# A change to a kernel

A Trainium2 kernel in Tile for eight cores. Each change is traced through the code before it is run; then its result is given, and at the end why.

## The inputs

From the reference program:

~~~python
D_MODEL = 2048
BATCH = 1
SEQ = 256
DEPTH = 1
N_MIXERS = 2
N_A = (DEPTH + N_MIXERS - 1) // N_MIXERS
N_B = DEPTH // N_MIXERS
HEAD_DIM = 64
N_MAPS = D_MODEL // HEAD_DIM
DA_HEADS = N_MAPS // 2
DA_VDIM = 2 * HEAD_DIM
SW_Q_HEADS = N_MAPS
SW_KV_HEADS = 4
SW_WINDOW = 128
BLOCK = 128
NUM_BUCKETS = 32
MAX_DISTANCE = 128
D_FF = 5632
CONV_WIDTH = 3
EPS = 1e-6
kernel_name = "hybrid_diffattn_swa_sink_convffn"
_drawn_inputs = setup_float32
def setup_float32(seed: int = 0) -> dict:
    key = jax.random.key(0)
    ks = jax.random.split(key, 23)
    def nrm(k, shape, scale):
        return jax.random.normal(k, shape, jnp.float32) * scale
    da_w = 2 * DA_HEADS * 2 * HEAD_DIM + DA_HEADS * DA_VDIM
    sw_w = (SW_Q_HEADS + 2 * SW_KV_HEADS) * HEAD_DIM
    return {
        "x": nrm(ks[0], (BATCH, SEQ, D_MODEL), 1.0),
        "rel_table": nrm(ks[1], (NUM_BUCKETS, N_MAPS), 0.5),
        "attn_norm_g": 1.0 + nrm(ks[2], (DEPTH, D_MODEL), 0.02),
        "ffn_norm_g": 1.0 + nrm(ks[3], (DEPTH, D_MODEL), 0.02),
        "da_w_qkv": nrm(ks[4], (N_A, D_MODEL, da_w), D_MODEL ** -0.5),
        "da_w_o": nrm(ks[5], (N_A, DA_HEADS * DA_VDIM, D_MODEL), (DA_HEADS * DA_VDIM) ** -0.5),
        "da_q_gain": 1.0 + nrm(ks[6], (N_A, HEAD_DIM), 0.02),
        "da_k_gain": 1.0 + nrm(ks[7], (N_A, HEAD_DIM), 0.02),
        "da_lam_q1": nrm(ks[8], (N_A, HEAD_DIM), 0.1),
        "da_lam_k1": nrm(ks[9], (N_A, HEAD_DIM), 0.1),
        "da_lam_q2": nrm(ks[10], (N_A, HEAD_DIM), 0.1),
        "da_lam_k2": nrm(ks[11], (N_A, HEAD_DIM), 0.1),
        "da_sub_gain": 1.0 + nrm(ks[12], (N_A, DA_VDIM), 0.02),
        "sw_w_qkv": nrm(ks[13], (N_B, D_MODEL, sw_w), D_MODEL ** -0.5),
        "sw_w_o": nrm(ks[14], (N_B, SW_Q_HEADS * HEAD_DIM, D_MODEL), (SW_Q_HEADS * HEAD_DIM) ** -0.5),
        "sw_q_gain": 1.0 + nrm(ks[15], (N_B, HEAD_DIM), 0.02),
        "sw_k_gain": 1.0 + nrm(ks[16], (N_B, HEAD_DIM), 0.02),
        "sw_sinks": nrm(ks[17], (N_B, SW_Q_HEADS), 1.0),
        "ffn_w_in": nrm(ks[18], (DEPTH, D_MODEL, 2 * D_FF), D_MODEL ** -0.5),
        "ffn_conv_w": nrm(ks[19], (DEPTH, CONV_WIDTH, 2 * D_FF), CONV_WIDTH ** -0.5),
        "ffn_conv_b": nrm(ks[20], (DEPTH, 2 * D_FF), 0.02),
        "ffn_w_out": nrm(ks[21], (DEPTH, D_FF, D_MODEL), D_FF ** -0.5),
    }
def setup_float32(seed=0):
    import zlib
    import numpy as np
    out = dict(_drawn_inputs(seed))
    spreads = {}
    factors = {'ffn_norm_g': 4.816,
     'da_q_gain': 3.904,
     'da_k_gain': 4.201,
     'da_lam_k1': 8.0,
     'da_lam_q2': 8.0,
     'da_sub_gain': 4.448,
     'ffn_conv_b': 4.697}
    for name, (base, spread) in spreads.items():
        noise = np.random.default_rng([zlib.crc32(name.encode()), seed]).standard_normal(out[name].shape)
        drawn = base * np.exp(spread * noise) if base else spread * noise
        out[name] = __import__('jax').numpy.asarray(drawn.astype(out[name].dtype))
    for name, factor in factors.items():
        out[name] = (out[name] * factor).astype(out[name].dtype)
    return out
def setup_inputs():
    return {k: jnp.asarray(v).astype(jnp.bfloat16) for k, v in setup_float32(0).items()}
~~~

## The kernel

This version passes the check below.

~~~python
import numpy as np
import ml_dtypes
import concourse.bass as bass
import concourse.tile as tile
from concourse import mybir
BF = mybir.dt.bfloat16
F32 = mybir.dt.float32
F16 = mybir.dt.float16
ACTF = mybir.ActivationFunctionType
ALU = mybir.AluOpType
AX = mybir.AxisListType
EPS = 1e-6
LAM_INIT = 0.2
GROUPS = [list(range(8))]
OUTSTANDING = 5
def input_shard_spec():
    ax = ("core_a", "core_b", "hbm")
    return {
        "rel_table": (None, ax),
        "ffn_norm_g": (None, ax),
        "da_w_o": (None, None, ax),
        "ffn_w_out": (None, None, ax),
    }
def _onehot_rev():
    d = 255 - np.arange(256)
    df = np.maximum(d, 1).astype(np.float32)
    large = 16 + (np.log(df / np.float32(16)) / np.float32(np.log(8.0)) * np.float32(16)).astype(np.int32)
    b = np.where(d < 16, d, np.minimum(large, 31))
    oh = np.zeros((32, 256), np.float32)
    oh[b, np.arange(256)] = 1.0
    return oh.astype(ml_dtypes.bfloat16)
def kernel(tc, ins, outs):
    nc = tc.nc
    out = outs[0]
    x = ins["x"]
    wqkv = ins["da_w_qkv"]
    w_in = ins["ffn_w_in"]
    act = nc.scalar.activation
    mm = nc.tensor.matmul
    SYNC = mybir.DependencyInfo(mybir.DependencyClass.Sync, mybir.DependencyReason.DATA)
    from contextlib import ExitStack
    with ExitStack() as es:
        sb = es.enter_context(tc.sbuf_pool(name="sb", bufs=1))
        wk2 = es.enter_context(tc.sbuf_pool(name="wk2", bufs=2))
        wp = es.enter_context(tc.sbuf_pool(name="wp", bufs=3))
        psz = es.enter_context(tc.psum_pool(name="psz", bufs=1))
        ps = es.enter_context(tc.psum_pool(name="ps", bufs=7))
        def bank(shape, dtype, name):
            return ps.tile(shape, dtype, name=name, tag="m")
        o_0 = [sb.tile([128, 8, 128], BF, name=f"o_0{h}") for h in range(2)]
        h_0 = [sb.tile([128, 8, 128], BF, name=f"h_0{cb}") for cb in range(2)]
        o_1 = sb.tile([128, 8, 2, 128], BF, name="o_1")
        h_1 = sb.tile([128, 8, 2, 128], BF, name="h_1")
        ssq_all = [sb.tile([8, 128], F32, name=f"ssq_all{t}") for t in range(2)]
        a_all = [[sb.tile([128, 8, 128], BF, name=f"a_all{j}_{t}") for t in range(2)] for j in range(5)]
        a_half = [sb.tile([128, 4, 128], BF, name=f"a_half_{t}") for t in range(2)]
        FIN = ((0, 0, 256), (1, 0, 192), (1, 192, 256))
        fin = [sb.tile([128, 8, 256], BF, name=f"fin{t}") for t in range(2)]
        landing = [fin[t][:, :, c0:c1] for t, c0, c1 in FIN]
        shared = [*o_0, o_1, *h_0, h_1, *ssq_all, *[b for a in a_all for b in a], *a_half]
        cc = es.enter_context(
            tc.collective(replica_groups=GROUPS, sems=len(shared) + len(FIN), shared_outs=[t[:] for t in shared] + [t[:] for t in fin])
        )
        sem_of = {id(t): s for t, s in zip(shared, cc.sems)}
        def gather_ap(s, dst, src, pattern="R p f -> S p R f", **kw):
            inc = cc.remote_dma_broadcast_einops(dst, src, remote_sem=s, repeat=pattern, **kw)
            cc.wait_inc(s, inc, acquire=[dst])
        def gather(dst, src, *args, **kw):
            gather_ap(sem_of[id(dst)], dst[:], src, *args, **kw)
        def gather2(dst, src):
            gather(dst, src, "R p b f -> S p R b f")
        es.enter_context(tc.manual_schedule(engines={mybir.EngineType.PE, mybir.EngineType.SP, mybir.EngineType.Activation, mybir.EngineType.DVE}))
        ones = sb.tile([128, 256], BF, name="ones")
        nc.vector.memset(ones[:], 1.0)
        ident = sb.tile([128, 128], BF, name="ident")
        nc.gpsimd.memset(ident[:], 0.0)
        nc.gpsimd.affine_select(out=ident[:], in_=ident[:], compare_op=ALU.not_equal, fill=1.0, base=0, pattern=[[-1, 128]], channel_multiplier=1)
        anti = sb.tile([128, 128], BF, name="anti")
        nc.gpsimd.memset(anti[:], 0.0)
        nc.gpsimd.affine_select(out=anti[:], in_=anti[:], compare_op=ALU.not_equal, fill=1.0, base=-127, pattern=[[1, 128]], channel_multiplier=1)
        rows1 = sb.tile([32, 128], BF, name="rows1")
        nc.vector.memset(rows1[:], 0.0)
        zt = psz.tile([128, 512], F32, name="zt", tag="z")
        def warm(n, cols=256):
            for _ in range(n):
                mm(zt[:, 0:cols], lhsT=ones[:, 0:128], rhs=ones[:, 0:cols], start=True, stop=True)
        nc.scalar.dma_start(out=rows1[0:16, :], in_=ins["attn_norm_g"][0, :].rearrange("(k p) -> k p", p=128))
        rel_sb = sb.tile([32, 4], BF, name="rel_sb")
        nc.scalar.dma_start(out=rel_sb[:], in_=ins["rel_table"][:, :])
        oh_d = nc.inline_tensor(_onehot_rev(), name="onehot_rev")
        oh = sb.tile([32, 256], BF, name="oh")
        nc.scalar.dma_start(out=oh[:], in_=oh_d[:, :])
        nc.scalar.preload_act_table_set("natural_log_exp_and_others")
        stream = []
        gate = []
        def load(dst, src):
            d = nc.sync.dma_start(out=dst, in_=src)
            if len(stream) >= OUTSTANDING:
                tc.add_manual_dep(d.ins, stream[-OUTSTANDING].ins.name, SYNC, reason="pace the weight stream")
            for g in gate:
                tc.add_manual_dep(d.ins, g.ins.name, SYNC, reason="leave the DMA engines to the exchange")
            stream.append(d)
        x_sb = [sb.tile([128, 2048], BF, name=f"x{t}") for t in range(2)]
        wq_sb, wk_sb, wv_sb = [wp.tile([128, 16, 256], BF, name=n, tag="w") for n in ("wq", "wk", "wv")]
        def load_x(t, hf):
            load(x_sb[t][:, hf * 1024:(hf + 1) * 1024], x[0, t * 128:(t + 1) * 128, hf * 1024:(hf + 1) * 1024])
        load_x(0, 0)
        load_x(0, 1)
        pid = nc.sync.partition_id()
        def load_w(w_sb, base, cs=range(4)):
            for c in cs:
                load(
                    w_sb[:, c * 4:(c + 1) * 4, :],
                    wqkv[0, c * 512:(c + 1) * 512, bass.ds(pid * 256 + base, 256)].rearrange("(k p) n -> p k n", p=128),
                )
        gr_d = nc.dram_tensor("gr_scratch", [4, 384], BF)
        gr_sb = sb.tile([4, 384], BF, name="gr_sb")
        btoe = sb.tile([128, 4, 256], BF, name="btoe")
        xs = sb.tile([128, 2, 256], BF, name="xs")
        wo_sb = sb.tile([128, 16, 256], BF, name="wo")
        wo_v = ins["da_w_o"][0].rearrange("(k p) n -> p k n", p=128)
        winA = sb.tile([128, 16, 512], BF, name="winA")
        winB = sb.tile([128, 16, 896], BF, name="winB")
        winH = sb.tile([128, 16, 128], BF, name="winH")
        w_in_v = w_in[0].rearrange("(k p) n -> p k n", p=128)
        wout_t = [wp.tile([128, 16, 256], BF, name=f"wout{j}", tag="w") for j in range(3)]
        wout_sb = [wout_t[j // 2][:, (j % 2) * 8:(j % 2) * 8 + 8, :] for j in range(5)]
        wouth_sb = wout_t[2][:, 8:12, :]
        w_out_v = ins["ffn_w_out"][0].rearrange("(r c) n -> c r n", c=704)
        def weights():
            for c in range(4):
                yield wo_sb[:, c * 4:(c + 1) * 4, :], wo_v[:, c * 4:(c + 1) * 4, :]
            for w_sb, off, n, width in ((winA, 0, 4, 256), (winB, 256, 2, 448)):
                for k in range(0, 16, n):
                    for g in range(2):
                        yield w_sb[:, k:k + n, g * width:(g + 1) * width], w_in_v[:, k:k + n, bass.ds(pid * 704 + g * 5632 + off, width)]
            for j in range(5):
                for q in range(2):
                    yield wout_sb[j][:, q * 4:(q + 1) * 4], w_out_v[j * 128:(j + 1) * 128, q * 4:(q + 1) * 4]
                    if j < 4:
                        r = j * 2 + q
                        yield wouth_sb[r * 16:(r + 1) * 16], ins["ffn_w_out"][0, r * 704 + 640:(r + 1) * 704].rearrange("(a p) n -> p a n", a=4)
        rest = weights()
        def load_next(n):
            for _, (dst, src) in zip(range(n), rest):
                load(dst, src)
        load_w(wq_sb, 0)
        rows1b = sb.tile([32, 128], BF, name="rows1b")
        nc.gpsimd.memset(rows1b[:], 0.0)
        for k, nm in ((0, "da_q_gain"), (1, "da_k_gain")):
            nc.gpsimd.dma_start(out=rows1b[k:k + 1, :].rearrange("o (t d) -> o t d", t=2), in_=ins[nm][0:1, :].unsqueeze(1).broadcast_to([1, 2, 64]))
        nc.gpsimd.dma_start(out=rows1b[2:3, :], in_=ins["da_sub_gain"][0:1, :])
        nc.gpsimd.dma_start(out=rows1b[3:5, :], in_=ins["ffn_norm_g"][0, :].rearrange("(k p) -> k p", p=128))
        lam_in = sb.tile([1, 4, 64], BF, name="lam_in")
        for k, nm in enumerate(("da_lam_q1", "da_lam_k1", "da_lam_q2", "da_lam_k2")):
            nc.gpsimd.dma_start(out=lam_in[:, k, :], in_=ins[nm][0:1, :])
        gpid = nc.gpsimd.partition_id()
        rows2 = sb.tile([64, 128], BF, name="rows2")
        nc.vector.memset(rows2[:], 0.0)
        cw, cb_ = ins["ffn_conv_w"], ins["ffn_conv_b"]
        for g in range(2):
            for tap in range(3):
                nc.gpsimd.dma_start(out=rows2[g * 20 + tap * 5: g * 20 + tap * 5 + 5, :], in_=cw[0, tap, bass.ds(gpid * 704 + g * 5632, 640)].rearrange("(j c) -> j c", c=128))
            nc.gpsimd.dma_start(out=rows2[g * 20 + 15:g * 20 + 20, :], in_=cb_[0, bass.ds(gpid * 704 + g * 5632, 640)].rearrange("(j c) -> j c", c=128))
            nc.gpsimd.dma_start(out=rows2[40:43, g * 64:(g + 1) * 64], in_=cw[0, :, bass.ds(gpid * 704 + g * 5632 + 640, 64)])
            nc.gpsimd.dma_start(out=rows2[43:44, g * 64:(g + 1) * 64], in_=cb_[0:1, bass.ds(gpid * 704 + g * 5632 + 640, 64)])
        bones = sb.tile([128, 128], BF, name="bones")
        nc.vector.memset(bones[:], 0.0)
        nc.vector.memset(bones[0:64, 0:64], 1.0 / 64)
        nc.vector.memset(bones[64:128, 64:128], 1.0 / 64)
        ones_f = sb.tile([8, 128], F32, name="ones_f")
        nc.vector.memset(ones_f[:], 1.0)
        eps_t = sb.tile([128, 2], F32, name="eps_t")
        nc.vector.memset(eps_t[:, 0:1], EPS)
        nc.vector.memset(eps_t[:, 1:2], EPS * EPS)
        nc.vector.memset(gr_sb[:], -1e30)
        ones_1 = sb.tile([1, 128], F32, name="ones_1")
        nc.vector.memset(ones_1[:], 1.0)
        conv_in = [sb.tile([128, 258], BF, name=f"conv_in{i}") for i in range(11)]
        for t_ in conv_in:
            nc.vector.memset(t_[:, 0:2], 0.0)
        cols1 = sb.tile([128, 32], F32, name="cols1")
        xT = [sb.tile([128, 16, 128], BF, name=f"xT{t}") for t in range(2)]
        scr = sb.tile([128, 1024], BF, name="scr")
        ssq4 = sb.tile([128, 2, 2], F32, name="ssq4")
        msx = sb.tile([128, 2], F32, name="msx")
        rx = sb.tile([128, 2], F32, name="rx")
        emx = sb.tile([128, 2, 128], BF, name="emx")
        def x_tr(t, c):
            pt = bank([128, 4, 128], BF, "pt")
            for k in range(4):
                nc.tensor.transpose(pt[:, k, :], x_sb[t][:, (c * 4 + k) * 128:(c * 4 + k + 1) * 128], ident[:])
            return pt
        def x_ev(t, c, pt, on_act):
            if on_act:
                for k in range(4):
                    act(xT[t][:, c * 4 + k, :], pt[:, k, :], ACTF.Copy, scale=cols1[:, c * 4 + k:c * 4 + k + 1])
            else:
                nc.vector.tensor_tensor(xT[t][:, c * 4:(c + 1) * 4, :], pt[:], cols1[:, c * 4:(c + 1) * 4].unsqueeze(2).broadcast_to([128, 4, 128]), ALU.mult)
        def x_squares(t, hfs=(0, 1)):
            for hf in hfs:
                act(scr[:], x_sb[t][:, hf * 1024:(hf + 1) * 1024], ACTF.Square, accum_out=ssq4[:, hf, t:t + 1])
        def x_stats(t):
            c = slice(t, t + 1)
            nc.vector.tensor_scalar(msx[:, c], ssq4[:, 0, c], ssq4[:, 1, c], 1.0 / 2048, ALU.add, ALU.mult)
            nc.vector.tensor_scalar(emx[:, t, :], ones[:, 0:128], msx[:, c], EPS, ALU.mult, ALU.mult)
        def x_rstd(t):
            c = slice(t, t + 1)
            act(rx[:, c], msx[:, c], ACTF.Ln, bias=eps_t[:, 0:1])
            act(rx[:, c], rx[:, c], ACTF.Exp, scale=-0.5)
        def proj(dst, w_sb, t, kts):
            for kt in kts:
                for h in range(2):
                    mm(dst[:, h, :], lhsT=w_sb[:, kt, h * 128:(h + 1) * 128], rhs=xT[t][:, kt, :], start=kt == 0 and h == 0, stop=kt == 15 and h == 1)
        pvv = [None, None]
        def proj_v(t, kts):
            for kt in kts:
                mm(pvv[t][:], lhsT=xT[t][:, kt, :], rhs=wv_sb[:, kt, :], start=kt == 0, stop=kt == 15)
        v_sb = [sb.tile([128, 256], BF, name=f"v_sb{t}") for t in range(2)]
        def v_copy(t):
            nc.vector.tensor_scalar(v_sb[t][:], pvv[t][:], rx[:, t:t + 1], None, ALU.mult)
        class Norm:
            def __init__(self, acc, t, gain, nm):
                self.acc, self.t, self.gain, self.nm = acc, t, gain, nm + str(t)
            def square(self):
                self.sq = sb.tile([128, 2, 128], BF, name="sq" + self.nm)
                act(self.sq[:], self.acc[:], ACTF.Square)
            def var(self):
                self.pv = bank([128, 2, 128], F32, "pv" + self.nm)
                mm(self.pv[:], lhsT=bones[:], rhs=self.sq[:], start=True, stop=False)
                for h in range(2):
                    mm(self.pv[:, h, :], lhsT=emx[:, self.t, :], rhs=ident[:], start=False, stop=h == 1)
            def rstd(self):
                self.rs = sb.tile([128, 2, 128], F32, name="rs" + self.nm)
                act(self.rs[:], self.pv[:], ACTF.Ln, bias=eps_t[:, 1:2])
                act(self.rs[:], self.rs[:], ACTF.Exp, scale=-0.5)
            def scale(self):
                n_ = sb.tile([128, 2, 128], F16, name="n" + self.nm)
                nc.vector.scalar_tensor_tensor(n_[:], self.acc[:], gains[:, self.gain:self.gain + 1], self.rs[:], ALU.mult, ALU.mult)
                return n_
        qn, kn = [None, None], [None, None]
        sc = [None, None]
        def score_bias(b):
            sc[b] = [bank([128, 2, 128 * (b + 1)], F32, f"s{b}_{m}") for m in range(2)]
            for m in range(2):
                for h in range(2):
                    mm(sc[b][m][:, h, :], lhsT=anti[:], rhs=btoe[:, 2 * h + m, 128 * (1 - b):256], start=h == 0, stop=False)
        def scores(b):
            for h in range(2):
                for kb in range(b + 1):
                    for m in range(2):
                        r = slice(m * 64, m * 64 + 64)
                        mm(sc[b][m][:, h, kb * 128:(kb + 1) * 128], lhsT=qn[b][r, h, :], rhs=kn[kb][r, h, :], start=False, stop=h == 1 and kb == b)
        zsum = [sb.tile([128, 4], F32, name=f"zsum{b}") for b in range(2)]
        nmax = [sb.tile([128, 4], F32, name=f"nmax{b}") for b in range(2)]
        zr = [sb.tile([128, 4], F32, name=f"zr{b}") for b in range(2)]
        pe = [sb.tile([128, 4, 128 * (b + 1)], BF, name=f"pe{b}") for b in range(2)]
        dg = [sb.tile([128, 4, 128], BF, name=f"dg{b}") for b in range(2)]
        def row_max(b):
            for m in range(2):
                nc.vector.tensor_reduce(nmax[b][:, 2 * m:2 * m + 2], sc[b][m][:], axis=AX.X, op=ALU.max, negate=True)
        def exps(b):
            for m in range(2):
                for h in range(2):
                    c = m * 2 + h
                    act(pe[b][:, c, :], sc[b][m][:, h, :], ACTF.Exp, bias=nmax[b][:, c:c + 1], accum_out=zsum[b][:, c:c + 1])
        def diags(b):
            nc.vector.reciprocal(zr[b][:], zsum[b][:])
            for h in range(2):
                act(dg[b][:, h, :], ident[:], ACTF.Copy, scale=zr[b][:, h:h + 1])
                nc.vector.tensor_scalar(dg[b][:, 2 + h, :], ident[:], zr[b][:, 2 + h:3 + h], nlam[:], ALU.mult, ALU.mult)
        po = [None, None]
        aT = [sb.tile([128, 2, b + 1, 128], BF, name=f"aT{b}") for b in range(2)]
        oT = [sb.tile([128, 2, 128], BF, name=f"oT{b}") for b in range(2)]
        ors = [sb.tile([128, 2, 128], F32, name=f"ors{b}") for b in range(2)]
        osq = [sb.tile([128, 2, 128], BF, name=f"osq{b}") for b in range(2)]
        def combine(b):
            pas = [bank([128, 2 - b, b + 1, 128], F32, f"pa{b}") for _ in range(b + 1)]
            for h in range(2):
                for kb in range(b + 1):
                    for m in range(2):
                        mm(pas[h * b][:, h * (1 - b), kb, :], lhsT=pe[b][:, 2 * m + h, kb * 128:(kb + 1) * 128], rhs=dg[b][:, 2 * m + h, :], start=m == 0, stop=m == 1)
            if b == 0:
                nc.vector.tensor_copy(aT[0][:], pas[0][:])
            else:
                for h in range(2):
                    nc.vector.tensor_copy(aT[1][:, h:h + 1], pas[h][:])
        def attend(b):
            po[b] = bank([128, 2, 128], F32, f"po{b}")
            for h in range(2):
                for kb in range(b + 1):
                    mm(po[b][:, h, :], lhsT=v_sb[kb][:, h * 128:(h + 1) * 128], rhs=aT[b][:, h, kb, :], start=kb == 0, stop=kb == b)
            for h in range(2):
                if b == 0:
                    act(osq[b][:, h, :], po[b][:, h, :], ACTF.Square)
            if b == 1:
                act(osq[b][:], po[b][:], ACTF.Square)
        def sub_norm(b):
            for hs in ((0,), (1,)) if b == 0 else ((0, 1),):
                sl = slice(hs[0], hs[-1] + 1)
                pov = bank([128, len(hs), 128], F32, f"pov{b}{hs[0]}")
                mm(pov[:], lhsT=ones[:, 0:128], rhs=osq[b][:, sl, :], start=True, stop=True)
                act(ors[b][:, sl, :], pov[:], ACTF.Ln, bias=eps_t[:, 0:1], scale=1.0 / 128)
                act(ors[b][:, sl, :], ors[b][:, sl, :], ACTF.Exp, scale=-0.5)
                g = nc.vector.scalar_tensor_tensor(oT[b][:, sl, :], po[b][:, sl, :], gains[:, 2:3], ors[b][:, sl, :], ALU.mult, ALU.mult)
                if b == 0:
                    gather(o_0[hs[0]], oT[b][:, hs[0], :])
                else:
                    gather2(o_1, oT[b][:])
            gate.append(g)
        hT = [sb.tile([128, 2, 128], BF, name=f"hT{t}") for t in range(2)]
        hsq = [sb.tile([128, 2, 128], BF, name=f"hsq{t}") for t in range(2)]
        gains = sb.tile([128, 8], F32, name="gains")
        def o_rhs(t, kt):
            return o_0[kt % 2][:, kt // 2, :] if t == 0 else o_1[:, kt // 2, kt % 2, :]
        def h_rhs(t, kt):
            return h_0[kt % 2][:, kt // 2, :] if t == 0 else h_1[:, kt // 2, kt % 2, :]
        def out_proj(t):
            ph = [bank([128, 128], F32, f"ph{t}{cb}") for cb in range(2)]
            for cb in range(2):
                mm(ph[cb][:], lhsT=xs[:, t, cb * 128:(cb + 1) * 128], rhs=ident[:], start=True, stop=False)
            for i in range(2):
                for cb in range(2):
                    for r in range(8):
                        kt = 2 * r + i
                        mm(ph[cb][:], lhsT=wo_sb[:, kt, cb * 128:(cb + 1) * 128], rhs=o_rhs(t, kt), start=False, stop=i == 1 and r == 7)
            hg = sb.tile([128, 2, 128], BF, name=f"hg{t}")
            for cb in range(2):
                g_ = nc.vector.tensor_scalar(hg[:, cb, :], ph[cb][:], gains[:, 3 + cb:4 + cb], None, ALU.mult)
                if t == 0:
                    gather(h_0[cb], hg[:, cb, :])
            if t == 1:
                gather2(h_1, hg[:])
            gate.append(g_)
            for cb in range(2):
                act(hsq[t][:, cb, :], ph[cb][:], ACTF.Square)
            for cb in range(2):
                act(hT[t][:, cb, :], ph[cb][:], ACTF.Copy)
        def row_sums(t):
            pss = bank([1, 128], F32, f"pss{t}")
            for cb in range(2):
                mm(pss[:], lhsT=ones[:, 0:1], rhs=hsq[t][:, cb, :], start=cb == 0, stop=cb == 1)
            ssq = sb.tile([1, 128], F32, name=f"ssq{t}")
            nc.vector.tensor_copy(ssq[:], pss[:])
            gather(ssq_all[t], ssq[:], "R p f -> S (R p) f")
        warm(8)
        pts = [x_tr(0, c) for c in range(2)]
        p1 = bank([128, 32], BF, "p1")
        nc.tensor.transpose(p1[:], rows1[:], ident[0:32, 0:32])
        nc.vector.tensor_copy(cols1[:], p1[:])
        x_ev(0, 0, pts[0], False)
        x_ev(0, 1, pts[1], True)
        pr = bank([4, 256], F32, "pr")
        mm(pr[:], lhsT=rel_sb[:], rhs=oh[:], start=True, stop=True)
        nc.vector.tensor_copy(gr_sb[:, 0:256], pr[:])
        load_w(wk_sb, 2048, range(1))
        nc.sync.dma_start(out=gr_d[:, :], in_=gr_sb[:])
        load_w(wk_sb, 2048, range(1, 4))
        base_ap = gr_d[:, :]
        nc.sync.dma_start(out=btoe[:], in_=bass.AP(base_ap.tensor, 0, [[1, 128], [384, 4], [1, 256]]))
        load_x(1, 0)
        load_x(1, 1)
        load_w(wv_sb, 4096)
        load(xs[:], x[0, :, bass.ds(pid * 256, 256)].rearrange("(t p) n -> p t n", p=128))
        load_next(6)
        for c in range(2, 4):
            x_ev(0, c, x_tr(0, c), False)
        x_squares(0)
        x_stats(0)
        pq = bank([128, 2, 128], F32, "pq0")
        proj(pq, wq_sb, 0, range(16))
        lsum = sb.tile([1, 2], F32, name="lsum")
        lprod = sb.tile([1, 2, 64], F32, name="lprod")
        for k in range(2):
            nc.vector.tensor_tensor(lprod[:, k, :], lam_in[:, 2 * k, :], lam_in[:, 2 * k + 1, :], ALU.mult)
        nc.vector.reduce_sum(lsum[:], lprod[:], axis=AX.X)
        act(lsum[:], lsum[:], ACTF.Exp)
        nlam1 = sb.tile([1, 1], F32, name="nlam1")
        nc.vector.tensor_tensor(nlam1[:], lsum[:, 1:2], lsum[:, 0:1], ALU.subtract)
        nc.vector.tensor_scalar(nlam1[:], nlam1[:], -LAM_INIT, None, ALU.add)
        p1b = bank([128, 32], BF, "p1b")
        nc.tensor.transpose(p1b[:], rows1b[:], ident[0:32, 0:32])
        nc.vector.tensor_copy(gains[:, 0:5], p1b[:, 0:5])
        nc.vector.tensor_scalar(gains[:, 0:1], gains[:, 0:1], 0.125, None, ALU.mult)
        nc.vector.tensor_scalar(gains[:, 2:3], gains[:, 2:3], 1.0 - LAM_INIT, None, ALU.mult)
        q0 = Norm(pq, 0, 0, "q")
        q0.square()
        pk = bank([128, 2, 128], F32, "pk0")
        proj(pk, wk_sb, 0, range(16))
        k0 = Norm(pk, 0, 1, "k")
        k0.square()
        plam = bank([128, 1], F32, "plam")
        mm(plam[:], lhsT=ones_1[:], rhs=nlam1[:], start=True, stop=True)
        nlam = sb.tile([128, 1], F32, name="nlam")
        nc.vector.tensor_copy(nlam[:], plam[:])
        q0.var()
        q0.rstd()
        k0.var()
        k0.rstd()
        qn[0] = q0.scale()
        pts = [x_tr(1, 0)]
        score_bias(0)
        warm(3)
        x_ev(1, 0, pts[0], False)
        kn[0] = k0.scale()
        x_squares(1, (0,))
        pts.append(x_tr(1, 1))
        scores(0)
        row_max(0)
        exps(0)
        x_ev(1, 1, pts[1], False)
        pts = [x_tr(1, c) for c in (2, 3)]
        x_ev(1, 2, pts[0], False)
        pq = bank([128, 2, 128], F32, "pq1")
        pvv[0] = bank([128, 256], F32, "pvv0")
        x_rstd(0)
        proj_v(0, range(0, 8))
        proj(pq, wq_sb, 1, range(0, 8))
        proj_v(0, range(8, 16))
        diags(0)
        x_squares(1, (1,))
        combine(0)
        v_copy(0)
        x_ev(1, 3, pts[1], False)
        x_stats(1)
        proj(pq, wq_sb, 1, range(8, 12))
        attend(0)
        proj(pq, wq_sb, 1, range(12, 16))
        q1 = Norm(pq, 1, 0, "q")
        pk = bank([128, 2, 128], F32, "pk1")
        sub_norm(0)
        load_next(3)
        q1.square()
        proj(pk, wk_sb, 1, range(0, 16))
        q1.var()
        q1.rstd()
        qn[1] = q1.scale()
        x_rstd(1)
        k1 = Norm(pk, 1, 1, "k")
        k1.square()
        pvv[1] = bank([128, 256], F32, "pvv1")
        proj_v(1, range(0, 6))
        k1.var()
        k1.rstd()
        kn[1] = k1.scale()
        proj_v(1, range(6, 8))
        out_proj(0)
        load_next(13)
        proj_v(1, range(8, 16))
        score_bias(1)
        scores(1)
        v_copy(1)
        row_max(1)
        row_sums(0)
        exps(1)
        p2 = bank([128, 64], BF, "p2")
        nc.tensor.transpose(p2[:], rows2[:], ident[0:64, 0:64])
        cols2 = sb.tile([128, 64], F32, name="cols2")
        nc.vector.tensor_copy(cols2[:], p2[:])
        diags(1)
        rB = sb.tile([128, 256], F32, name="rB")
        def row_stats(t):
            prs = bank([128, 128], F32, f"prs{t}")
            mm(prs[:], lhsT=ones_f[:], rhs=ssq_all[t][:], start=True, stop=True)
            act(rB[:, t * 128:(t + 1) * 128], prs[:], ACTF.Ln, bias=eps_t[:, 0:1], scale=1.0 / 2048)
            act(rB[:, t * 128:(t + 1) * 128], rB[:, t * 128:(t + 1) * 128], ACTF.Exp, scale=-0.5)
        def up(regions, t, kts, after=()):
            for kt in kts:
                if kt in after:
                    after[kt]()
                for dst, w_sb, col, first, last in regions:
                    mm(dst, lhsT=w_sb[:, kt, col:col + 128], rhs=h_rhs(t, kt), start=first and kt == 0, stop=last and kt == 15)
        COLS = [(winA, 0), (winA, 256), (winA, 128), (winA, 384), (winB, 0), (winB, 448), (winB, 128), (winB, 576), (winB, 256), (winB, 704), (winH, 0)]
        def regions(pu, blocks):
            return [(pu[:, i, :], *COLS[b], i == 0, i == len(blocks) - 1) for i, b in enumerate(blocks)]
        def tap(blk, k):
            if blk == 10:
                return cols2[:, 40 + k:41 + k]
            c = blk % 2 * 20 + k * 5 + blk // 2
            return cols2[:, c:c + 1]
        class Block:
            def __init__(self, j, t, pus):
                self.j, self.t, self.pus = j, t, pus
                self.blks = (10,) if j == 5 else (2 * j, 2 * j + 1)
                self.c = [sb.tile([128, 128], BF, name=f"c{j}_{t}_{i}") for i in range(len(pus))]
                self.lo = 2 + t * 128
            def s1(self):
                lo, t = self.lo, self.t
                for pu, blk, c1 in zip(self.pus, self.blks, self.c):
                    tt = conv_in[blk]
                    nc.vector.tensor_tensor(tt[:, lo:lo + 128], pu, rB[:, t * 128:(t + 1) * 128], ALU.mult)
                    act(c1[:], tt[:, lo:lo + 128], ACTF.Identity, scale=tap(blk, 2), bias=tap(blk, 3))
                return self
            def s2(self):
                for c1, blk in zip(self.c, self.blks):
                    for k in (1, 0):
                        nc.vector.scalar_tensor_tensor(c1[:], conv_in[blk][:, self.lo - 2 + k:self.lo + 126 + k], tap(blk, k), c1[:], ALU.mult, ALU.add)
                return self
            def silu(self):
                n = 64 if self.j == 5 else 128
                if self.j == 5:
                    self.up = wk2.tile([64, 128], BF, name="uph")
                    act(self.up[:], self.c[0][64:128, :], ACTF.Copy)
                else:
                    self.up = self.c[1]
                self.sg = wk2.tile([n, 128], BF, name="sg")
                act(self.sg[:], self.c[0][0:n, :], ACTF.Silu)
                return self
            def s3(self):
                j, t = self.j, self.t
                aj = sb.tile([64 if j == 5 else 128, 128], BF, name=f"aj{j}_{t}")
                nc.vector.tensor_tensor(aj[:], self.sg[:], self.up[:], ALU.mult)
                if j == 5:
                    gather(a_half[t], aj[:], "R (a p) f -> S (R p) a f", sizes={"a": 4})
                else:
                    gather(a_all[j][t], aj[:])
        def fin_1():
            sub_norm(1)
        pu = bank([128, 4, 128], F32, "puA0")
        up(regions(pu, (0, 1, 2, 3)), 0, (0, 2, 4, 6, 1, 3, 5, *range(7, 16)), {13: lambda: combine(1)})
        t0 = [Block(j, 0, (pu[:, 2 * j, :], pu[:, 2 * j + 1, :])) for j in range(2)]
        pu = bank([128, 4, 128], F32, "puB0")
        r0 = regions(pu, (4, 5, 6, 7))
        up(r0, 0, range(0, 6), {1: lambda: attend(1), 3: fin_1, 5: lambda: row_stats(0)})
        load_next(100)
        for b in t0:
            b.s1().s2()
        out_proj(1)
        for g in range(2):
            act(winH[:, :, g * 64:(g + 1) * 64], winB[:, :, g * 448 + 384:g * 448 + 448], ACTF.Copy)
        up(r0, 0, range(6, 16), {9: lambda: row_sums(1)})
        t0 += [Block(j, 0, (pu[:, 2 * j - 4, :], pu[:, 2 * j - 3, :])) for j in (2, 3)]
        pu = bank([128, 2, 128], F32, "puB1")
        up(regions(pu, (8, 9)), 0, range(16))
        t0.append(Block(4, 0, (pu[:, 0, :], pu[:, 1, :])))
        for b in t0[2:4]:
            b.s1().s2()
        row_stats(1)
        nc.scalar.preload_act_table(ACTF.Silu)
        t0[4].s1().s2()
        for b in t0[:4]:
            b.silu().s3()
        pu = bank([128, 1, 128], F32, "puB2")
        up(regions(pu, (10,)), 0, range(16))
        t0.append(Block(5, 0, (pu[:, 0, :],)))
        prev = t0[4].silu()
        todo = [t0[5]]
        for j in range(6):
            blks = (10,) if j == 5 else (2 * j, 2 * j + 1)
            pu = bank([128, len(blks), 128], F32, f"pu{j}")
            up(regions(pu, blks), 1, range(16))
            todo.append(Block(j, 1, [pu[:, i, :] for i in range(len(blks))]))
        for b in todo:
            b.s1()
            prev.s3()
            prev = b.s2().silu()
        prev.s3()
        for i, (t, c0, c1) in enumerate(FIN):
            pout = bank([128, c1 - c0], F32, f"pout{i}")
            for cb in range(2):
                lo, hi = max(c0, cb * 128), min(c1, cb * 128 + 128)
                if lo < hi:
                    mm(pout[:, lo - c0:hi - c0], lhsT=hT[t][:, cb, :], rhs=ident[:, lo - cb * 128:hi - cb * 128], start=lo == c0, stop=False)
            for j in range(5):
                for r in range(8):
                    mm(pout[:], lhsT=a_all[j][t][:, r, :], rhs=wout_sb[j][:, r, c0:c1], start=False, stop=False)
            for a in range(4):
                mm(pout[:], lhsT=a_half[t][:, a, :], rhs=wouth_sb[:, a, c0:c1], start=False, stop=a == 3)
            ob = sb.tile([128, c1 - c0], BF, name=f"ob{i}")
            nc.vector.tensor_copy(ob[:], pout[:])
            gather_ap(cc.sems[len(shared) + i], landing[i], ob[:])
            if i != 1:
                nc.sync.dma_start(out=out[0, t * 128:(t + 1) * 128, :].rearrange("p (r n) -> p r n", r=8), in_=fin[t][:])
~~~

## The check

Each version is built for the chip and then run in the instruction-level simulator with its race detector on. The run must end, and the outputs must be finite and agree with the reference within bounds. A version can fail by a data race, a semaphore race, a deadlock, NaN or inf, wrong values, a read of memory that it has not written, or a refusal by the build. The simulator fills memory that was never written with NaN and refuses most reads of bytes that still belong to an earlier tile. Tile gives a tile its slot at its first write; tiles of one tag take their slots in the order in which the code first writes them, while other ready work may be reordered; a deadlock over slots is found when the kernel is built. The race detector takes semaphore waits and drains, with what follows from them, as order. Queue order serves between TensorE's matmuls and transposes, except in the row-tile case below; on another engine it does not order a compute instruction's write after an earlier compute instruction's read, whatever the distance. It also counts as data races, when nothing orders them, two engines on one PSUM bank and 32-partition quadrant, reads included; two matmuls from different row tiles of one tiling mode into one bank and quadrant; and two Pool instructions in which different Q7 cores both read or both write the same 16 partitions, the cores being counted from each operand's start partition. A wait on an engine's compute instruction covers its earlier compute instructions. Most reads of SBUF or PSUM bytes last written under another tensor's name are refused, padding included.

## Change 1, to the kernel above

~~~diff
--- before.py
+++ after.py
@@ -47,17 +47,15 @@
         ps = es.enter_context(tc.psum_pool(name="ps", bufs=7))
         def bank(shape, dtype, name):
             return ps.tile(shape, dtype, name=name, tag="m")
-        o_0 = [sb.tile([128, 8, 128], BF, name=f"o_0{h}") for h in range(2)]
-        h_0 = [sb.tile([128, 8, 128], BF, name=f"h_0{cb}") for cb in range(2)]
-        o_1 = sb.tile([128, 8, 2, 128], BF, name="o_1")
-        h_1 = sb.tile([128, 8, 2, 128], BF, name="h_1")
+        o_all = [[sb.tile([128, 8, 128], BF, name=f"o_all{t}{h}") for h in range(2)] for t in range(2)]
+        h_all = [[sb.tile([128, 8, 128], BF, name=f"h_all{t}{cb}") for cb in range(2)] for t in range(2)]
         ssq_all = [sb.tile([8, 128], F32, name=f"ssq_all{t}") for t in range(2)]
         a_all = [[sb.tile([128, 8, 128], BF, name=f"a_all{j}_{t}") for t in range(2)] for j in range(5)]
         a_half = [sb.tile([128, 4, 128], BF, name=f"a_half_{t}") for t in range(2)]
         FIN = ((0, 0, 256), (1, 0, 192), (1, 192, 256))
         fin = [sb.tile([128, 8, 256], BF, name=f"fin{t}") for t in range(2)]
         landing = [fin[t][:, :, c0:c1] for t, c0, c1 in FIN]
-        shared = [*o_0, o_1, *h_0, h_1, *ssq_all, *[b for a in a_all for b in a], *a_half]
+        shared = [*o_all[0], *o_all[1], *h_all[0], *h_all[1], *ssq_all, *[b for a in a_all for b in a], *a_half]
         cc = es.enter_context(
             tc.collective(replica_groups=GROUPS, sems=len(shared) + len(FIN), shared_outs=[t[:] for t in shared] + [t[:] for t in fin])
         )
@@ -67,8 +65,6 @@
             cc.wait_inc(s, inc, acquire=[dst])
         def gather(dst, src, *args, **kw):
             gather_ap(sem_of[id(dst)], dst[:], src, *args, **kw)
-        def gather2(dst, src):
-            gather(dst, src, "R p b f -> S p R b f")
         es.enter_context(tc.manual_schedule(engines={mybir.EngineType.PE, mybir.EngineType.SP, mybir.EngineType.Activation, mybir.EngineType.DVE}))
         ones = sb.tile([128, 256], BF, name="ones")
         nc.vector.memset(ones[:], 1.0)
@@ -290,31 +286,23 @@
             for h in range(2):
                 for kb in range(b + 1):
                     mm(po[b][:, h, :], lhsT=v_sb[kb][:, h * 128:(h + 1) * 128], rhs=aT[b][:, h, kb, :], start=kb == 0, stop=kb == b)
+            act(osq[b][:], po[b][:], ACTF.Square)
+        def sub_norm(b):
+            pov = bank([128, 2, 128], F32, f"pov{b}")
+            mm(pov[:], lhsT=ones[:, 0:128], rhs=osq[b][:], start=True, stop=True)
             for h in range(2):
-                if b == 0:
-                    act(osq[b][:, h, :], po[b][:, h, :], ACTF.Square)
-            if b == 1:
-                act(osq[b][:], po[b][:], ACTF.Square)
-        def sub_norm(b):
-            for hs in ((0,), (1,)) if b == 0 else ((0, 1),):
-                sl = slice(hs[0], hs[-1] + 1)
-                pov = bank([128, len(hs), 128], F32, f"pov{b}{hs[0]}")
-                mm(pov[:], lhsT=ones[:, 0:128], rhs=osq[b][:, sl, :], start=True, stop=True)
-                act(ors[b][:, sl, :], pov[:], ACTF.Ln, bias=eps_t[:, 0:1], scale=1.0 / 128)
-                act(ors[b][:, sl, :], ors[b][:, sl, :], ACTF.Exp, scale=-0.5)
-                g = nc.vector.scalar_tensor_tensor(oT[b][:, sl, :], po[b][:, sl, :], gains[:, 2:3], ors[b][:, sl, :], ALU.mult, ALU.mult)
-                if b == 0:
-                    gather(o_0[hs[0]], oT[b][:, hs[0], :])
-                else:
-                    gather2(o_1, oT[b][:])
+                act(ors[b][:, h, :], pov[:, h, :], ACTF.Ln, bias=eps_t[:, 0:1], scale=1.0 / 128)
+                act(ors[b][:, h, :], ors[b][:, h, :], ACTF.Exp, scale=-0.5)
+                g = nc.vector.scalar_tensor_tensor(oT[b][:, h, :], po[b][:, h, :], gains[:, 2:3], ors[b][:, h, :], ALU.mult, ALU.mult)
+                gather(o_all[b][h], oT[b][:, h, :])
             gate.append(g)
         hT = [sb.tile([128, 2, 128], BF, name=f"hT{t}") for t in range(2)]
         hsq = [sb.tile([128, 2, 128], BF, name=f"hsq{t}") for t in range(2)]
         gains = sb.tile([128, 8], F32, name="gains")
         def o_rhs(t, kt):
-            return o_0[kt % 2][:, kt // 2, :] if t == 0 else o_1[:, kt // 2, kt % 2, :]
+            return o_all[t][kt % 2][:, kt // 2, :]
         def h_rhs(t, kt):
-            return h_0[kt % 2][:, kt // 2, :] if t == 0 else h_1[:, kt // 2, kt % 2, :]
+            return h_all[t][kt % 2][:, kt // 2, :]
         def out_proj(t):
             ph = [bank([128, 128], F32, f"ph{t}{cb}") for cb in range(2)]
             for cb in range(2):
@@ -327,10 +315,7 @@
             hg = sb.tile([128, 2, 128], BF, name=f"hg{t}")
             for cb in range(2):
                 g_ = nc.vector.tensor_scalar(hg[:, cb, :], ph[cb][:], gains[:, 3 + cb:4 + cb], None, ALU.mult)
-                if t == 0:
-                    gather(h_0[cb], hg[:, cb, :])
-            if t == 1:
-                gather2(h_1, hg[:])
+                gather(h_all[t][cb], hg[:, cb, :])
             gate.append(g_)
             for cb in range(2):
                 act(hsq[t][:, cb, :], ph[cb][:], ACTF.Square)
@@ -362,13 +347,28 @@
         load_x(1, 1)
         load_w(wv_sb, 4096)
         load(xs[:], x[0, :, bass.ds(pid * 256, 256)].rearrange("(t p) n -> p t n", p=128))
-        load_next(6)
+        load_next(4)
         for c in range(2, 4):
             x_ev(0, c, x_tr(0, c), False)
         x_squares(0)
         x_stats(0)
         pq = bank([128, 2, 128], F32, "pq0")
         proj(pq, wq_sb, 0, range(16))
+        p1b = bank([128, 32], BF, "p1b")
+        nc.tensor.transpose(p1b[:], rows1b[:], ident[0:32, 0:32])
+        nc.vector.tensor_copy(gains[:, 0:5], p1b[:, 0:5])
+        nc.vector.tensor_scalar(gains[:, 0:1], gains[:, 0:1], 0.125, None, ALU.mult)
+        nc.vector.tensor_scalar(gains[:, 2:3], gains[:, 2:3], 1.0 - LAM_INIT, None, ALU.mult)
+        q0 = Norm(pq, 0, 0, "q")
+        q0.square()
+        pk = bank([128, 2, 128], F32, "pk0")
+        proj(pk, wk_sb, 0, range(0, 4))
+        q0.var()
+        q0.rstd()
+        proj(pk, wk_sb, 0, range(4, 16))
+        qn[0] = q0.scale()
+        k0 = Norm(pk, 0, 1, "k")
+        k0.square()
         lsum = sb.tile([1, 2], F32, name="lsum")
         lprod = sb.tile([1, 2, 64], F32, name="lprod")
         for k in range(2):
@@ -378,32 +378,17 @@
         nlam1 = sb.tile([1, 1], F32, name="nlam1")
         nc.vector.tensor_tensor(nlam1[:], lsum[:, 1:2], lsum[:, 0:1], ALU.subtract)
         nc.vector.tensor_scalar(nlam1[:], nlam1[:], -LAM_INIT, None, ALU.add)
-        p1b = bank([128, 32], BF, "p1b")
-        nc.tensor.transpose(p1b[:], rows1b[:], ident[0:32, 0:32])
-        nc.vector.tensor_copy(gains[:, 0:5], p1b[:, 0:5])
-        nc.vector.tensor_scalar(gains[:, 0:1], gains[:, 0:1], 0.125, None, ALU.mult)
-        nc.vector.tensor_scalar(gains[:, 2:3], gains[:, 2:3], 1.0 - LAM_INIT, None, ALU.mult)
-        q0 = Norm(pq, 0, 0, "q")
-        q0.square()
-        pk = bank([128, 2, 128], F32, "pk0")
-        proj(pk, wk_sb, 0, range(16))
-        k0 = Norm(pk, 0, 1, "k")
-        k0.square()
+        score_bias(0)
+        k0.var()
+        k0.rstd()
+        pts = [x_tr(1, 0)]
         plam = bank([128, 1], F32, "plam")
         mm(plam[:], lhsT=ones_1[:], rhs=nlam1[:], start=True, stop=True)
         nlam = sb.tile([128, 1], F32, name="nlam")
+        warm(2)
+        kn[0] = k0.scale()
         nc.vector.tensor_copy(nlam[:], plam[:])
-        q0.var()
-        q0.rstd()
-        k0.var()
-        k0.rstd()
-        qn[0] = q0.scale()
-        pts = [x_tr(1, 0)]
-        score_bias(0)
-        warm(3)
-        x_ev(1, 0, pts[0], False)
-        kn[0] = k0.scale()
-        x_squares(1, (0,))
+        x_ev(1, 0, pts[0], True)
         pts.append(x_tr(1, 1))
         scores(0)
         row_max(0)
@@ -411,48 +396,50 @@
         x_ev(1, 1, pts[1], False)
         pts = [x_tr(1, c) for c in (2, 3)]
         x_ev(1, 2, pts[0], False)
-        pq = bank([128, 2, 128], F32, "pq1")
         pvv[0] = bank([128, 256], F32, "pvv0")
         x_rstd(0)
-        proj_v(0, range(0, 8))
-        proj(pq, wq_sb, 1, range(0, 8))
-        proj_v(0, range(8, 16))
+        proj_v(0, range(0, 12))
         diags(0)
-        x_squares(1, (1,))
+        x_ev(1, 3, pts[1], False)
         combine(0)
+        x_squares(1, (0,))
+        proj_v(0, range(12, 16))
         v_copy(0)
-        x_ev(1, 3, pts[1], False)
-        x_stats(1)
-        proj(pq, wq_sb, 1, range(8, 12))
+        pq = bank([128, 2, 128], F32, "pq1")
+        proj(pq, wq_sb, 1, range(0, 4))
         attend(0)
-        proj(pq, wq_sb, 1, range(12, 16))
-        q1 = Norm(pq, 1, 0, "q")
-        pk = bank([128, 2, 128], F32, "pk1")
+        proj(pq, wq_sb, 1, range(4, 8))
         sub_norm(0)
         load_next(3)
+        x_squares(1, (1,))
+        x_stats(1)
+        proj(pq, wq_sb, 1, range(8, 16))
+        q1 = Norm(pq, 1, 0, "q")
         q1.square()
-        proj(pk, wk_sb, 1, range(0, 16))
+        pk = bank([128, 2, 128], F32, "pk1")
+        proj(pk, wk_sb, 1, range(0, 10))
         q1.var()
         q1.rstd()
         qn[1] = q1.scale()
-        x_rstd(1)
+        out_proj(0)
+        load_next(10)
+        proj(pk, wk_sb, 1, range(10, 16))
         k1 = Norm(pk, 1, 1, "k")
         k1.square()
         pvv[1] = bank([128, 256], F32, "pvv1")
-        proj_v(1, range(0, 6))
+        proj_v(1, range(0, 5))
+        x_rstd(1)
         k1.var()
         k1.rstd()
         kn[1] = k1.scale()
-        proj_v(1, range(6, 8))
-        out_proj(0)
-        load_next(13)
-        proj_v(1, range(8, 16))
         score_bias(1)
+        proj_v(1, range(5, 11))
         scores(1)
-        v_copy(1)
         row_max(1)
         row_sums(0)
         exps(1)
+        proj_v(1, range(11, 16))
+        v_copy(1)
         p2 = bank([128, 64], BF, "p2")
         nc.tensor.transpose(p2[:], rows2[:], ident[0:64, 0:64])
         cols2 = sb.tile([128, 64], F32, name="cols2")
@@ -517,15 +504,16 @@
         def fin_1():
             sub_norm(1)
         pu = bank([128, 4, 128], F32, "puA0")
-        up(regions(pu, (0, 1, 2, 3)), 0, (0, 2, 4, 6, 1, 3, 5, *range(7, 16)), {13: lambda: combine(1)})
+        up(regions(pu, (0, 1, 2, 3)), 0, (0, 2, 4, 6, 1, 3, 5, *range(7, 16)), {11: lambda: combine(1)})
         t0 = [Block(j, 0, (pu[:, 2 * j, :], pu[:, 2 * j + 1, :])) for j in range(2)]
         pu = bank([128, 4, 128], F32, "puB0")
         r0 = regions(pu, (4, 5, 6, 7))
-        up(r0, 0, range(0, 6), {1: lambda: attend(1), 3: fin_1, 5: lambda: row_stats(0)})
-        load_next(100)
+        up(r0, 0, range(0, 6), {0: lambda: attend(1), 2: fin_1, 5: lambda: row_stats(0)})
+        load_next(4)
         for b in t0:
             b.s1().s2()
         out_proj(1)
+        load_next(100)
         for g in range(2):
             act(winH[:, :, g * 64:(g + 1) * 64], winB[:, :, g * 448 + 384:g * 448 + 448], ACTF.Copy)
         up(r0, 0, range(6, 16), {9: lambda: row_sums(1)})
~~~

### Trace

1. The hunks in order.
- Tiles: `o_0`, `o_1`, `h_0`, `h_1` become `o_all[t][h]` and `h_all[t][cb]`, each [128, 8, 128] BF. `shared` and the semaphore list follow; `gather2` goes.
- `attend`: one Square over both heads for either block. `sub_norm`: one `pov` [128, 2, 128] per block, then per-head Ln, Exp, multiply and gather.
- `o_rhs`, `h_rhs`, `out_proj`: the new tiles and one gather per half for both t.
- Early weight stream: `load_next(6)` becomes `load_next(4)`.
- Block 0: `p1b`/`gains`, the q norm, `score_bias(0)`, `plam` and the k norm are reordered; `x_ev(1, 0, ...)` goes to ScalarE.
- Middle: `proj_v(0)`, `x_squares(1)`, `pq1`, `pk1` and `pvv1` are reordered; `load_next(13)` becomes `load_next(10)` after `out_proj(0)`.
- FFN start: `combine(1)` at 11, `attend(1)` at 0, `fin_1` at 2; `load_next(100)` becomes `load_next(4)`, with the 100 moved behind `out_proj(1)`.

2. Shared tiles. `o_1` was 8·2·128 BF = 4096 bytes per partition; two tiles of 2048 replace it, and the same holds for h. There is no growth. `shared` counts 4 + 4 + 2 + 10 + 2 = 22, plus 3 for FIN, so 25 semaphores against 23. `sems=len(shared) + len(FIN)` and `cc.sems[len(shared) + i]` both follow the list. Each gather has its own destination and semaphore, so no two gathers' increments meet on one wait.

3. Indices. `o_rhs(1, kt)` reads `o_all[1][kt % 2][:, kt // 2, :]`: kt 0 is half 0 of rank 0, kt 7 is half 1 of rank 3, kt 15 is half 1 of rank 7. That is head or column block kt in the old order. `h_rhs` is the same. The default pattern "R p f -> S p R f" takes a [128, 128] source, which `oT[b][:, h, :]` and `hg[:, cb, :]` are. This closes.

4. `sub_norm`. `pov` of [128, 2, 128] F32 is 1024 bytes, within one 2 KiB bank, and the matmul streams 256 columns. `osq[b]` is fully written by the single Square. ScalarE reads `pov` while VectorE reads `po[b]`, which is another tile and so another bank. `g` is the last head's instruction. Closed by `pov = bank([128, 2, 128], F32, f"pov{b}")`.

5. Do the seven PSUM slots of tag "m" still suffice in program order?
- Block 0: `pq0`, `p1b` (freed by the copy), `pk0`, `pv` (freed by `rstd`). After `qn[0]` only `pk0` lives. Two score tiles make 3, the k `pv` 4, freed to 3, `x_tr(1, 0)` 4, `plam` 5. `kn[0]`, the nlam copy and `x_ev(1, 0)` leave the two score tiles, `x_tr(1, 1)` makes 3.
- Middle: after the exps, `pts` 2 and 3 give 2, then `pvv0` 2 after one eviction, `pa0` 2, then `pq1`, `po0`, `pov0` make 3. `pk1` with the q `pv` reaches 3, `out_proj(0)` adds two to `pk1` for 3. `pvv1` with `pk1` and `pv` is 3, the score tiles with `pvv1` are 3, `pss0` makes 4.
- FFN: `puA0` with two `pa1` is 3; `puA0`, `puB0`, `po1`, `pov1` are 4.
The peak is 5, and each freed slot is freed by earlier instructions. No slot cycle appears.

6. Producers for the reordered reads. `gains` is written before `q0.scale()`. `emx[:, 1, :]` comes from `x_stats(1)`, which follows both `x_squares(1, ...)` and precedes `q1.var()`. `rx[:, 1:2]` comes from `x_rstd(1)` before `v_copy(1)`. `nlam` is copied before `diags(0)`. `v_sb[1]` is complete before `attend(1)`. `xT[1]` chunk 0 is now written by ScalarE through `ACTF.Copy` with a `cols1` scale, as `x_ev(0, 1, pts[1], True)` does; the Trainium skill's PSUM page lets ScalarE read PSUM in any dtype. All close.

7. The weight stream has shifted. Are the weights of each matmul loaded before the matmul in code order? The generator `weights()` yields, by index:
- 0–3: `wo_sb` chunks;
- 4–11: `winA`, k = 0, 4, 8, 12, two halves g each;
- 12–27: `winB`, step 2: 12 is k0 g0, 13 is k0 g1, 14 is k2 g0, 15 is k2 g1, 16 is k4 g0, 17 is k4 g1, 18 is k6 g0, and so on to 27;
- from 28: `wout`.
`zip(range(n), rest)` asks the range first, so each call takes exactly n entries and drops none.

8. Totals after the change. `load_next(4)` gives 0–3, `load_next(3)` gives 4–6, `load_next(10)` gives 7–16. `out_proj(0)` reads `wo_sb`, indices 0–3: covered. The first `up` with `puA0` reads `winA`, indices 4–11: covered.

9. Next comes `up(r0, 0, range(0, 6), {0: ..., 2: ..., 5: ...})` with r0 over blocks 4, 5, 6, 7, whose `COLS` are `(winB, 0)`, `(winB, 448)`, `(winB, 128)`, `(winB, 576)`. The trips:
- kt 0 and 1: indices 12 and 13, issued.
- kt 2 and 3: indices 14 and 15, issued.
- kt 4: columns 0 and 128 come from index 16, issued. Columns 448:576 and 576:704 come from index 17, k4 g1, which is not issued.
- kt 5: the same g1 half is missing.
The callbacks at 0, 2 and 5 are `attend(1)`, `fin_1` and `row_stats(0)`; none calls `load_next`. Index 17 is issued first by the `load_next(4)` printed after this `up`.

10. Could another writer have filled `winB[:, 4:6, 448:896]`? `winB` is a single allocation from pool `sb` with bufs=1. Its only writer is `load` from the generator; `winH` is copied out of it and does not write to it. Could the scheduler move the later load ahead? In code order the matmul's read comes first, so the load is a write after that read and Tile makes it wait for the matmul. Queue timing cannot rescue it.

11. Before the change the counts 6 + 3 + 13 = 22 covered indices 0–21, so kt 4 and 5 (indices 16 and 17) were present. The new total of 17 stops one entry short.

12. Later loads. `load_next(4)` brings 17–20, and `load_next(100)` after `out_proj(1)` brings the rest before the `winH` copies and before `up(r0, 0, range(6, 16))`. The gate on `out_proj(1)` names a VectorE instruction traced earlier, which needs no later weight. No cycle arises there.

13. Weighing. Shapes, semaphores, indices, slots and norm order all close. One fault remains, and it is certain on every schedule: the matmuls at kt 4 and 5 into `puB0` take as stationary operand the bytes `winB[:, 4:6, 448:704]`, which nothing has written yet. The simulator holds NaN in such bytes, so NaN in `puB0` would be the visible effect of the same read. The forecast is a failure by a read of never-written memory, with NaN as the alternative name for it.

Verdict before the run: it reads memory that it has not written, or goes out of bounds (chance of passing: 3 in 100).

### Result

The version read memory that it had not written, or went out of bounds.

~~~text
concourse.bass_interp.WorkerFailure: Worker process crashed during simulation: 2 (exit code 1), 3 (exit code 1)
Worker 2 raised RuntimeError: Attempt to read data for sbuf tensor winB_173 (id: 46) accessed memory that's uninitialized
(The other workers' errors are in this exception's `raised`, and on stderr.)
~~~

## Trying a fix

Step 9 found this fault: `winB_173` in worker 2's message is `winB`, whose entry 17 is not issued before `puB0` reads kt 4 and 5. A repair must issue an eighteenth entry by then; raising `load_next(10)` does so and keeps the later split.

~~~diff
--- before.py
+++ after.py
@@ -423,5 +423,5 @@
         qn[1] = q1.scale()
         out_proj(0)
-        load_next(10)
+        load_next(11)
         proj(pk, wk_sb, 1, range(10, 16))
         k1 = Norm(pk, 1, 1, "k")
~~~

The early calls now issue 4 + 3 + 11 = 18 entries, indices 0 to 17, so both halves of `winB` at kt 0 to 5 precede the first `puB0` matmuls. The next `load_next(4)` brings 18 to 21, and the last call brings the rest before kt 6 and the `winH` copies. No tile grows, and the extra load waits only for earlier instructions. The remaining risk is a race in the reordering that the failed read hid. Chance of passing: 90 in 100.

The patched version passed the check.

The run confirms that the one added entry removes the refused read, and that the reordering it hid passes too; the patched version was not run on a chip. The patch cures the fault and gives up no part of the change: one more `winB` load is queued earlier, and the later `load_next(4)` now ends at index 21. `load_next(5)` in place of the early `load_next(4)` would reach the same total.

## Why change 1 failed

The rule is that of the check: a version can fail by a read of memory that it has not written, as this matmul's read does. Before the change, the calls ahead of this `up` issued indices 0–21, four entries past the last one its six trips read. Those counts alone put the loads ahead of the reads.

A chip would be harmed (not run). By the code the load comes after the read, so the matmul would multiply by whatever SBUF held, and `puB0` would be wrong.

The trace in hindsight. The forecast was right, by the true cause. Step 9 decided it, on the entry list of step 7 and the counts of steps 8 and 11, which recount correctly.

Step 5 is false in "The peak is 5". The closing part holds seven banks of tag "m": `puB2`, kept by `todo = [t0[5]]`, and the six `pu{j}` tiles, none evicted until the `b.s1()` loop. Seven equals `bufs=7`, so it fits, and the change does not touch it.

The result settles step 13's doubt between two names: the simulator refused the read itself. Of step 12, the patched version carries the same later `load_next(4)` and `load_next(100)` and passed, so no cycle was there.

To carry over. When a change alters the counts passed to a shared load generator, number its entries and compare the last entry issued before each consumer with the highest entry that consumer reads. Here that means both column halves of the last k; with entries numbered from 0, a total of 17 issues only up to index 16.
